# A change to a kernel

A Trainium2 kernel in Tile. Each change is traced through the code before it is run; then its result is given, and at the end why.

## The inputs

From the reference program:

~~~python
D_MODEL = 1024
BATCH = 1
SEQ = 512
DEPTH = 1
NSA_WIDTH = D_MODEL // 2
POOL_WIDTH = D_MODEL // 4
SGU_WIDTH = D_MODEL // 4
MIX_WIDTH = NSA_WIDTH + POOL_WIDTH + SGU_WIDTH
NSA_HEADS = 8
NSA_KV_GROUPS = 2
HEADS_PER_GROUP = NSA_HEADS // NSA_KV_GROUPS
HEAD_DIM = NSA_WIDTH // NSA_HEADS
KV_WIDTH = NSA_KV_GROUPS * HEAD_DIM
GATE_WIDTH = NSA_HEADS * 3
CMP_STRIDE = 16
CMP_LEN = 2 * CMP_STRIDE
CMP_HIDDEN = 2 * HEAD_DIM
SEL_BLOCK = 64
SEL_TOPK = 16
N_LOCAL_SEL = 2
SEL_RATIO = SEL_BLOCK // CMP_STRIDE
SEL_AGG = (1.0, 2.0, 2.0, 2.0, 1.0)
FORCE_SCORE = 1e9
WINDOW = 512
Q_BLOCK = 128
REL_BUCKETS = 32
REL_MAX_DIST = 1024
POOL_WINDOWS = (2, 4, 8, 16)
POOL_GROUPS = len(POOL_WINDOWS)
POOL_CH = POOL_WIDTH // POOL_GROUPS
SGU_GROUPS = 4
SGU_CH = SGU_WIDTH // SGU_GROUPS
SGU_CHUNK = 128
IN_WIDTHS = (NSA_WIDTH, KV_WIDTH, KV_WIDTH, KV_WIDTH, KV_WIDTH, KV_WIDTH, KV_WIDTH,
             GATE_WIDTH, POOL_WIDTH, SGU_WIDTH, SGU_WIDTH)
MEM_LEN = 256
def setup_inputs(seed: int = 0) -> dict:
    key = jax.random.key(seed)
    ks = iter(jax.random.split(key, 40))
    def nrm(shape, scale):
        return jax.random.normal(next(ks), shape, F32) * scale
    def gain(shape):
        return 1.0 + 0.1 * jax.random.normal(next(ks), shape, F32)
    L, D, H2 = DEPTH, D_MODEL, 2 * FFN_HIDDEN
    return {
        'x': nrm((BATCH, SEQ, D), 1.0),
        'mem': nrm((BATCH, MEM_LEN, D), 1.0),
        'rel_bias': nrm((REL_BUCKETS, NSA_HEADS), 0.2),
        'mix_norm_pre': gain((L, D)),
        'mix_norm_post': gain((L, D)),
        'w_in': nrm((L, D, IN_WIDTH), D ** -0.5),
        'cmp_pos': nrm((L, 2, CMP_LEN, HEAD_DIM), 0.1),
        'cmp_w1': nrm((L, 2, CMP_LEN, HEAD_DIM, CMP_HIDDEN), (CMP_LEN * HEAD_DIM) ** -0.5),
        'cmp_b1': nrm((L, 2, CMP_HIDDEN), 0.01),
        'cmp_w2': nrm((L, 2, CMP_HIDDEN, HEAD_DIM), CMP_HIDDEN ** -0.5),
        'cmp_b2': nrm((L, 2, HEAD_DIM), 0.01),
        'pool_w': nrm((L, POOL_GROUPS, POOL_CH, POOL_CH), POOL_CH ** -0.5),
        'pool_scale': gain((L, POOL_WIDTH)),
        'sgu_norm_g': gain((L, SGU_WIDTH)),
        'sgu_norm_b': nrm((L, SGU_WIDTH), 0.01),
        'sgu_w': nrm((L, SGU_GROUPS, SGU_CHUNK, SGU_CHUNK), SGU_CHUNK ** -0.5),
        'sgu_b': gain((L, SGU_GROUPS, SGU_CHUNK)),
        'w_out': nrm((L, MIX_WIDTH, D), MIX_WIDTH ** -0.5),
        'mem_norm_pre': gain((L, D)),
        'mem_norm_kv': gain((L, D)),
        'mem_norm_post': gain((L, D)),
        'w_mq': nrm((L, D, D), D ** -0.5),
        'w_mk': nrm((L, D, D), D ** -0.5),
        'w_mv': nrm((L, D, D), D ** -0.5),
        'w_mo': nrm((L, D, D), D ** -0.5),
        'ffn_norm_pre': gain((L, D)),
        'ffn_norm_post': gain((L, D)),
        'w_up': nrm((L, D, H2), D ** -0.5),
        'conv_w': nrm((L, CONV_WIDTH, H2), CONV_WIDTH ** -0.5),
        'conv_b': nrm((L, H2), 0.01),
        'w_down': nrm((L, FFN_HIDDEN, D), FFN_HIDDEN ** -0.5),
    }
def setup_inputs(seed=0):
    import zlib
    import numpy as np
    out = dict(_drawn_inputs(seed))
    spreads = {}
    factors = {'cmp_b1': 23.272, 'cmp_b2': 8.0, 'sgu_norm_b': 8.0, 'conv_b': 8.0}
    for name, (base, spread) in spreads.items():
        noise = np.random.default_rng([zlib.crc32(name.encode()), seed]).standard_normal(out[name].shape)
        drawn = base * np.exp(spread * noise) if base else spread * noise
        out[name] = __import__('jax').numpy.asarray(drawn.astype(out[name].dtype))
    for name, factor in factors.items():
        out[name] = (out[name] * factor).astype(out[name].dtype)
    return out
~~~

## The kernel

This version passes the check below. Parts that the changes do not touch are left out, as marked.

~~~python
import math
from contextlib import ExitStack
import numpy as np
import concourse.bass as bass
import concourse.tile as tile
from concourse import mybir
from concourse._compat import with_exitstack
F32 = mybir.dt.float32
F32R = mybir.dt.float32r
BF16 = mybir.dt.bfloat16
AF = mybir.ActivationFunctionType
OP = mybir.AluOpType
AX = mybir.AxisListType
PSUM = bass.MemoryType.PSUM
S, D, P = 512, 1024, 128
KT = D // P
TT = S // P
NH, HD = 8, 64
NCMP = S // 16 - 1
ML = 256
H2, FH = 5632, 2816
FT = FH // P
NBUCK = 32
XR = 640
EPS = 1e-6
BIG = 1e30
# ... lines 27 to 41 left out
def trunk_kernel(ctx, tc, x, mem, rel_bias, mix_norm_pre, mix_norm_post, w_in, cmp_pos, cmp_w1,
# ... lines 43 to 47 left out
    w_in, w_out, w_up, w_down = w_in[0], w_out[0], w_up[0], w_down[0]
    w_mq, w_mk, w_mv, w_mo = w_mq[0], w_mk[0], w_mv[0], w_mo[0]
    def pool_of(stack, name, bufs=1, **k):
        return stack.enter_context(tc.tile_pool(name=name, bufs=bufs, reuse_waits="tile", **k))
    def f(ap):
        return ap.bitcast(F32)
    def split(hi, lo, src, eng=None):
        lo_eng, hi_eng = eng if isinstance(eng, tuple) else (eng or nc.vector, None)
        return (nc.scalar.copy(hi, src) if hi_eng is None else hi_eng.tensor_copy(hi, src),
                lo_eng.tensor_tensor(lo, src, f(hi), OP.subtract))
# ... lines 58 to 62 left out
    def slot8(name, dt=F32):
        return mf.tile([P, 4, S], dt, name=name, tag="m8")
    def slot2(k, name, dt=F32):
        return mf.tile([P, S], dt, name=name, tag=f"m2{k}")
    def slot16(k, shape, name, dt=F32R):
        return rp.tile(shape, dt, name=name, tag=f"a{k}")
    ident = cst.tile([P, P], F32, name="ident")
    neghalf = cst.tile([P, 4], F32, name="neghalf")
    nc.vector.memset(neghalf, -0.5)
    tabA = cst.tile([P, P], F32, name="tabA")
    tabB = cst.tile([P, 89], F32, name="tabB")
    def small(name):
        return cst.tile([P, 4], F32, name=name, tag=name, bufs=4)
    def gain(dst, src):
        nc.sync.dma_start(dst, bass.AP(tensor=src.tensor, offset=src.offset, ap=[[0, P], [1, D]]))
        return dst
    def power(t, n):
        r = small("nr")[:, :n]
        nc.gpsimd.tensor_tensor(r, t, neghalf[:, :n], OP.pow)
        return r
    def norm_T(src, g, dst, i, junk, hn, pstile, parts=2):
        t = None
        for half in range(parts):
# ... lines 86 to 107 left out
    def post_first(o, g, y, junk):
        ss = small("ss")[:, 0:1]
        nc.scalar.activation(junk, o, AF.Square, accum_out=ss)
        t = small("nt2")[:, 0:1]
        nc.vector.tensor_scalar(t, ss, 1.0 / D, EPS, OP.mult, OP.add)
        nc.vector.tensor_tensor(y, o, g[:, 0:512], OP.mult)
        return t
    def post_second(o, g, y0, y1, t0, xs, junk, done=None):
        ss = small("s2")[:, 0:1]
        nc.scalar.activation(junk, o, AF.Square, accum_out=ss)
        nc.vector.tensor_tensor(y1, o, g[:, 512:1024], OP.mult)
        t = small("n2")[:, 0:1]
        nc.vector.scalar_tensor_tensor(t, ss, 1.0 / D, t0, OP.mult, OP.add)
        r = power(t, 1)
        for k, y in ((0, y0), (1, y1)):
            c = slice(k * 512, k * 512 + 512)
            nc.vector.scalar_tensor_tensor(xs[:, c], y, r, xs[:, c], OP.mult, OP.add)
            if done is not None:
                done(c)
    def raw_load(raw, parts, nk, half):
        ncol = sum(src.shape[1] for src in parts)
        rv = raw[:, :nk // 2 * ncol].rearrange("p (k c) -> p k c", k=nk // 2)
        c0 = 0
        for src in parts:
            w = src.shape[1]
            sr = src.rearrange("(k p) c -> p k c", p=P)
            nc.sync.dma_start(rv[:, :, c0:c0 + w], sr[:, half * nk // 2:(half + 1) * nk // 2, :])
            c0 += w
    def wload(parts, nk, ncol, pool=None, engs=(None, None), raws=None):
        pool = pool or wpool
        hi = pool.tile([P, 2048], F32R, name="wh")
        lo = pool.tile([P, 2048], F32R, name="wl")
        n = nk // 2 * ncol
        for half in range(2):
            raw = raws[half] if raws else wpool.tile([P, 1024], F32, name="wr", bufs=3)
            if not raws:
                raw_load(raw, parts, nk, half)
            split(hi[:, half * n:half * n + n], lo[:, half * n:half * n + n], raw[:, :n], engs[half])
        return (hi[:, :2 * n].rearrange("p (k c) -> p k c", k=nk),
                lo[:, :2 * n].rearrange("p (k c) -> p k c", k=nk))
    def mm3(o, lh, ll, rh, rl, first, last):
        nc.tensor.matmul(o, lh, rh, start=first, stop=False)
        nc.tensor.matmul(o, lh, rl, start=False, stop=False)
        nc.tensor.matmul(o, ll, rh, start=False, stop=last)
    def after(*insts):
        st = ExitStack()
        for i_ in insts:
            if i_ is not None:
                st.enter_context(tc.issue_after(i_.ins))
        return st
    FREE = (None,) * KT
    def chan(o, w, c0, act, h=None, pace=FREE):
        wh, wl = w
        ah, al = act
        hs = slice(None) if h is None else h
        for k in range(KT):
            with after(pace[k]):
                mm3(o, wh[:, k, c0:c0 + P], wl[:, k, c0:c0 + P], ah[:, hs, k, :], al[:, hs, k, :],
                    k == 0, k == KT - 1)
    def hv(o):
        return o.rearrange("p (h c) -> p h c", h=2)
    def chan_halves(jobs, act):
        for h in range(2):
            for o, w, c0 in jobs:
                chan(hv(o)[:, h], w, c0, act, h)
    def tokmm(o, act, i, w, kk, first, last, pace=FREE):
        h, c = i // 2, slice(i % 2 * P, i % 2 * P + P)
        for k in range(4):
            kt = kk * 4 + k
            with after(pace[k]):
                mm3(o, act[0][:, h, kt, c], act[1][:, h, kt, c], w[0][:, k, :], w[1][:, k, :],
                    first and k == 0, last and k == 3)
    def tokrow(o, act, i, ws, order, pace=FREE):
        for n, kk in enumerate(order):
            tokmm(o, act, i, ws[kk], kk, n == 0, n == 1, pace[n * 4:])
    def act_pair(pool, tag):
        return (pool.tile([P, 2, KT, 256], F32R, name=tag + "h", tag=tag + "h"),
                pool.tile([P, 2, KT, 256], F32R, name=tag + "l", tag=tag + "l"))
    mixn = slot8("mixn")
    mixs = [slot2(k, f"mixs{k}") for k in range(4)]
    hT = (slot16(0, [P, 2, KT, 256], "hTh"), slot16(1, [P, 2, KT, 256], "hTl"))
    with ExitStack() as at:
        att = pool_of(at, "att")
        ps = pool_of(at, "ps1", space=PSUM)
        def mm_tile():
            return ps.tile([P, S], F32, name="mm", tag="mm", bufs=2)
        def qk_tile(shape=(P, S)):
            return ps.tile(list(shape), F32, name="qk", tag="qk", bufs=3)
        def tp_tile():
            return ps.tile([P, 4, P], F32, name="tp", tag="tp", bufs=2)
        QA = [att.tile([P, 4, S], F32R, name=f"q{g}", tag=f"q{g}") for g in range(2)]
        Q = [QA[h // 4][:, h % 4, :] for h in range(NH)]
        KHL = [att.tile([P, 2, 2, S], F32R, name=f"khl{g}", tag=f"khl{g}") for g in range(2)]
        KH, KL = [k[:, 0] for k in KHL], [k[:, 1] for k in KHL]
        V = att.tile([P, TT, 2, 2, P], F32R, name="vall")
        KC = att.tile([P, 608], F32R, name="kc")
        CB = att.tile([P, NH, 32], F32, name="cb")
        scr2 = tc.dram_tile([NH, 16, XR // 16], F32, name="fscr2")
        VC = [att.tile([P, 4, P], F32R, name=f"vc{g}") for g in range(2)]
        G = att.tile([P, TT, 24], F32, name="gates")
        gx = att.tile([P, TT, 24], F32, name="gx")
        pc = att.tile([P, 2, 17], F32, name="pc")
        scr = tc.dram_tile([NH, XR], F32, name="fscr")
        with ExitStack() as p0:
            xp = pool_of(p0, "xp")
            xt = [xp.tile([P, D], F32, name=f"xt{i}") for i in range(TT)]
            grow = xp.tile([1, D], F32, name="grow")
            ones = xp.tile([1, P], F32, name="ones")
            nc.vector.memset(ones, 1.0)
            nc.scalar.dma_start(grow, mix_norm_pre)
            raws = [[xp.tile([P, D], F32, name=f"raw{a}{b}") for b in range(2)] for a in range(2)]
# ... lines 219 to 228 left out
            idi = xp.tile([P, P], mybir.dt.int32, name="idi")
            nc.gpsimd.iota(idi, pattern=[[1, P]], base=0, channel_multiplier=-1)
            nc.vector.tensor_scalar(ident, idi, 0.0, None, op0=OP.is_equal)
            junk = xp.tile([P, D], BF16, name="junk")
            gpre = [qk_tile(), ps.tile([P, S], F32, name="av", tag="av", bufs=1)]
            for half in range(2):
                nc.tensor.matmul(gpre[half], ones, grow[:, half * 512:half * 512 + 512], start=True, stop=True)
            def norm0(i):
                norm_T(xt[i], gpre, hT, i, junk,
                       lambda k: xp.tile([P, 512], F32, name="hn", tag="hn", bufs=2), tp_tile, 1)
            norm0(0)
            norm0(1)
            pl = (nc.gpsimd, nc.gpsimd)
            w_c = wload(c_parts, KT, 256, engs=pl, raws=raws[0])
            for i in range(2, TT):
                norm0(i)
            w_k = wload(k_parts, KT, 256, engs=pl, raws=raws[1])
            smA = xp.tile([P, P], F32, name="smA")
            smB = xp.tile([89, P], F32, name="smB")
# ... lines 248 to 257 left out
            oh = xp.tile([64, XR], F32, name="oh")
            q.dma_start(oh, onehot)
            q.dma_start(pc, pconst)
            rb = xp.tile([64, 32], F32, name="rb")
# ... lines 262 to 264 left out
            rbn = xp.tile([64, 32], F32, name="rbn")
            nc.vector.tensor_scalar(rbn[0:32], rb[0:32], -1.0, None, OP.mult)
            nc.vector.tensor_copy(rbn[32:64], rb[32:64])
            for tab, sm, n in ((tabA, smA, P), (tabB, smB, 89)):
                pt = tp_tile().rearrange("p a b -> p (a b)")
                nc.tensor.transpose(pt[:, :n], sm[:n, :], ident[:n, :n])
                nc.vector.tensor_copy(tab[:, :n], pt[:, :n])
            fs = xp.tile([32, XR], F32, name="fs")
            for a, b in ((0, 512), (512, XR)):
                pf = tp_tile().rearrange("p a b -> p (a b)")[:32, :b - a]
                nc.tensor.matmul(pf, rbn, oh[:, a:b], start=True, stop=True)
                nc.vector.tensor_copy(fs[:, a:b], pf)
            nc.gpsimd.dma_start(scr, fs[:NH])
            fs2 = xp.tile([32, 16, XR // 16], F32, name="fs2")
            nc.vector.tensor_copy(fs2.rearrange("p b k -> p k b"), fs.rearrange("p (k b) -> p k b", b=16))
            nc.gpsimd.dma_start(scr2, fs2[:NH])
            s2 = scr2 if isinstance(scr2, bass.AP) else scr2[:]
            for h in range(NH):
                nc.gpsimd.dma_start(CB[:, h, :], bass.AP(tensor=s2.tensor, offset=s2.offset + h * XR,
                                                       ap=[[1, 8], [XR // 16, 16], [1, 32]]))
            nc.vector.memset(f(KC), 0.0)
        def q_load(g, pool=None):
            return wload([w_in[:, g * 256:(g + 1) * 256]], KT, 256, pool,
                         engs=(None, None if g else nc.gpsimd))
        def q_proj(g, w, pace=FREE * 2):
            for t in range(2):
                o = mm_tile()
                chan(hv(o), w, t * P, hT, None, pace[t * KT:])
                for s in range(2):
                    qh = Q[g * 4 + t * 2 + s]
                    src = o[s * 64:(s + 1) * 64, :]
                    nc.scalar.activation(qh[0:64, :], src, AF.Copy, scale=-0.125)
                    nc.vector.scalar_tensor_tensor(qh[64:128, :], src, -0.125, f(qh[0:64, :]),
                                                   OP.mult, OP.subtract)
        with ExitStack() as p1:
            cp = pool_of(p1, "cp")
            jobs = [(mm_tile(), w_c, 0), (mm_tile(), w_c, P), (qk_tile(), w_k, 0), (qk_tile(), w_k, P)]
            chan_halves(jobs, hT)
            w_q = q_load(0, cp)
            bk = []
            for kind in range(2):
                o = jobs[kind][0]
                b = cp.tile([P, 16, 2, NCMP], F32, name=f"bk{kind}")
                bk.append(b)
                for g in range(2):
                    for par in range(2):
                        src = o[g * 64:(g + 1) * 64, :]
                        src = bass.AP(tensor=src.tensor, offset=src.offset + par,
                                      ap=[src.ap[0], [2, 16], [16, NCMP]])
                        pos = tabA[par * 64:(par + 1) * 64, kind * 16:kind * 16 + 16]
                        nc.vector.tensor_tensor(
                            b[par * 64:(par + 1) * 64, :, g, :], src,
                            pos[:, :, None].to_broadcast([64, 16, NCMP]), OP.add)
            for br in range(2):
                o = jobs[2 + br][0]
                for g in range(2):
                    src = o[g * 64:(g + 1) * 64, :]
                    for r in range(2):
                        nc.scalar.copy(KH[g][r * 64:r * 64 + 64, br, :], src)
                    for r in range(2):
                        rr = slice(r * 64, r * 64 + 64)
                        nc.vector.tensor_tensor(KL[g][rr, br, :], src, f(KH[g][rr, br, :]), OP.subtract)
            hid = []
            for kind in range(2):
                w1 = []
                w1s = cmp_w1[0, kind].rearrange("(m two) d e -> (two d) m e", two=2)
                for m in range(2):
                    t_ = cp.tile([P, 1024], F32, name=f"w1_{kind}{m}")
                    nc.sync.dma_start(t_.rearrange("p (m e) -> p m e", m=8), w1s[:, m * 8:m * 8 + 8, :])
                    w1.append(t_)
                po = mm_tile()[:, :2 * NCMP]
                for m in range(16):
                    nc.tensor.matmul(po, w1[m // 8][:, m % 8 * P:m % 8 * P + P],
# ... lines 338 to 341 left out
                if kind == 0:
                    h = cp.tile([P, 2, 32], F32, name="hk")
# ... lines 344 to 346 left out
                else:
                    for g in range(2):
                        h = cp.tile([P, 4, 32], F32, name=f"hv{g}")
# ... lines 350 to 354 left out
            w2k = cp.tile([P, P], F32, name="w2k")
            for j in range(2):
                nc.sync.dma_start(w2k[:, j * 64:(j + 1) * 64], cmp_w2[0, 0])
            w2v = cp.tile([P, 64], F32, name="w2v")
            nc.sync.dma_start(w2v, cmp_w2[0, 1])
            b2v = cp.tile([P, 64], F32, name="b2v")
            b2a = cmp_b2[0, 1:2, :]
            nc.sync.dma_start(b2v, bass.AP(tensor=b2a.tensor, offset=b2a.offset, ap=[[0, P], [1, 64]]))
            bm = cp.tile([P, 4], F32, name="bm")
            nc.vector.memset(bm, 0.0)
            for h in range(4):
                nc.vector.memset(bm[32 * h:32 * h + 32, h:h + 1], 1.0)
            po = mm_tile()[:, :64]
            nc.tensor.matmul(po, w2k, hid[0].rearrange("p g c -> p (g c)"), start=True, stop=True)
            kc = cp.tile([P, 2, 32], F32, name="kc")
            nc.vector.tensor_scalar(kc, po.rearrange("p (g c) -> p g c", g=2), tabB[:, 88:89], None, OP.add)
            for g in range(2):
                split(KC[:, 96 + 256 * g:128 + 256 * g], KC[:, 224 + 256 * g:256 + 256 * g], kc[:, g])
            for g in range(2):
                po = mm_tile()[:, :64]
                nc.tensor.matmul(po, hid[1 + g].rearrange("p h c -> p (h c)"), w2v, start=True, stop=True)
                vt = cp.tile([P, 64], F32, name=f"vt{g}")
                nc.vector.tensor_tensor(vt, po, b2v, OP.add)
                vb = cp.tile([P, 4, 64], F32, name=f"vb{g}")
                nc.vector.tensor_tensor(vb, vt[:, None, :].to_broadcast([P, 4, 64]),
                                        bm[:, :, None].to_broadcast([P, 4, 64]), OP.mult)
                split(VC[g][:, :, 0:64], VC[g][:, :, 64:128], vb)
            q_proj(0, w_q)
            ws = [wload([w_in[kk * 512:kk * 512 + 512, 896:1024],
                         w_in[kk * 512:kk * 512 + 512, 1152:1304]], 4, 280, engs=(nc.gpsimd, nc.gpsimd))
                  for kk in range(2)]
            for i in range(TT):
                o = mm_tile()
                tokrow(o[:, :280], hT, i, ws, (0, 1))
                src = o[:, :256].rearrange("p (b g d) -> p b g d", b=2, g=2)
                nc.scalar.copy(V[:, i, :, :, 0:64], src)
                nc.vector.tensor_tensor(V[:, i, :, :, 64:128], src, f(V[:, i, :, :, 0:64]), OP.subtract)
                nc.vector.tensor_copy(gx[:, i, :], o[:, 256:280])
            nc.scalar.activation(G, gx, AF.Exp, scale=-1.0)
            nc.vector.tensor_scalar(G, G, 1.0, None, OP.add)
            nc.vector.reciprocal(G.rearrange("p a b -> p (a b)"), G.rearrange("p a b -> p (a b)"))
        with ExitStack() as p2:
            pp = pool_of(p2, "pp", 2)
            GV = G.rearrange("p i (h b) -> p i h b", b=3)
            sa_ = scr if isinstance(scr, bass.AP) else scr[:]
            MT, PC = {}, {}
            def load_bias(g):
                for p_ in range(2):
                    m = pp.tile([P, 2, S], F32, name="mbias", tag="mbias", bufs=2)
                    nc.sync.dma_start(m, bass.AP(tensor=sa_.tensor, offset=sa_.offset + (4 * g + 2 * p_) * XR,
                                                 ap=[[1, P], [XR, 2], [1, S]]))
                    MT[g, p_] = m
            def cmp_attention(g):
                ct = qk_tile()
                for h in range(4):
                    for hl in range(2):
                        c0 = 256 * g + 128 * hl + 96 - 32 * h
                        nc.tensor.matmul(ct, KC[:, c0:c0 + P], Q[g * 4 + h],
                                         start=h + hl == 0, stop=h + hl == 4)
                sc = pp.tile([P, TT, 4, 32], F32, name="sc", bufs=1)
                cs = sc.rearrange("p i h c -> p (i h c)")
                nc.scalar.copy(cs, ct)
                pcs = qk_tile((P, TT, P))
                for i in range(TT):
                    nc.tensor.transpose(pcs[:, i, :], cs[:, i * P:(i + 1) * P], ident)
                pcs = pcs.rearrange("p i (h c) -> p i h c", h=4)
                nc.gpsimd.memset(sc, BIG)
                for i in range(TT):
                    n = min(8 * i + 7, NCMP)
                    mb = CB[:, g * 4:g * 4 + 4, 8 * i + 7 - n:8 * i + 7][:, :, ::-1]
                    nc.vector.tensor_tensor(sc[:, i, :, :n], pcs[:, i, :, :n], mb, OP.add)
                nm = pp.tile([P, 16], F32, name="nm")
                scf = sc.rearrange("p i h c -> p (i h) c")
                nc.vector.tensor_reduce(nm, scf, AX.X, OP.min)
                nc.vector.tensor_scalar(nm, nm, 1e29, None, OP.min)
                nc.vector.tensor_tensor(scf, scf, nm[:, :, None].to_broadcast([P, 16, 32]), OP.subtract)
                nc.scalar.activation(sc, sc, AF.Exp, scale=-1.0)
                sm = pp.tile([P, TT, 4], F32, name="sms")
                smf = sm.rearrange("p i h -> p (i h)")
                nc.vector.tensor_reduce(smf, scf, AX.X, OP.add)
                nc.vector.tensor_scalar(smf, smf, 1.0, None, OP.max)
                nc.vector.reciprocal(smf, smf)
                nc.vector.tensor_tensor(sm, sm, GV[:, :, g * 4:g * 4 + 4, 0], OP.mult)
                nc.vector.tensor_tensor(scf, scf, smf[:, :, None].to_broadcast([P, 16, 32]), OP.mult)
                pt = tp_tile()
                for i in range(TT):
                    nc.tensor.transpose(pt[:, i, :], sc[:, i].rearrange("p h c -> p (h c)"), ident)
                PC[g] = (pp.tile([P, TT, P], F32R, name="pch", tag="pch", bufs=1),
                         pp.tile([P, TT, P], F32R, name="pcl", tag="pcl", bufs=1))
                split(PC[g][0], PC[g][1], pt)
            steps, AV = [], {}
            def scores(i, g, hp):
                n = P * (i + 1)
                nm = pp.tile([P, 2, 2], F32, name="anm", bufs=3)
                sm = pp.tile([P, 2, 2], F32, name="asm", bufs=3)
                pr = []
                for h_ in range(2):
                    hh = g * 4 + hp * 2 + h_
                    lq = Q[hh][:, i * P:(i + 1) * P]
                    pb = pp.tile([P, 2, S], F32, name="pb", bufs=6)
                    pr.append(pb)
                    ob = []
                    if i < 2:
                        o = qk_tile((P, 2, n))
                        nc.tensor.matmul(o, lq, KH[g][:, :, :n], start=True, stop=False)
                        nc.tensor.matmul(o, lq, KL[g][:, :, :n], start=False, stop=True)
                        ob = [o[:, 0, :], o[:, 1, :]]
                    else:
                        for br in range(2):
                            o = qk_tile((P, n))
                            nc.tensor.matmul(o, lq, KH[g][:, br, :n], start=True, stop=False)
                            nc.tensor.matmul(o, lq, KL[g][:, br, :n], start=False, stop=True)
                            ob.append(o)
                    for br in range(2):
                        mb = MT[g, hp][:, h_, 0:n][:, ::-1]
                        nc.vector.tensor_tensor_reduce(pb[:, br, :n], ob[br], mb, 1.0, BIG,
                                                       OP.add, OP.min, accum_out=nm[:, h_, br:br + 1])
                        nc.scalar.activation(pb[:, br, :n], pb[:, br, :n], AF.Exp,
                                             bias=nm[:, h_, br:br + 1], scale=-1.0,
                                             accum_out=sm[:, h_, br:br + 1])
                smf = sm.rearrange("p h b -> p (h b)")
                nc.vector.tensor_scalar(smf, smf, 1.0, None, OP.max)
                nc.vector.reciprocal(smf, smf)
                for h_ in range(2):
                    hh = g * 4 + hp * 2 + h_
                    for br in range(2):
                        nc.gpsimd.tensor_scalar(pr[h_][:, br, :n], pr[h_][:, br, :n], sm[:, h_, br:br + 1],
                                                GV[:, i, hh, 1 + br:2 + br], OP.mult, OP.mult)
                return pr
            def values(i, g, hp, pr):
                if hp == 0:
                    AV[g] = ps.tile([P, 4, P], F32, name="av", tag="av", bufs=1)
                av = AV[g]
                for j in range(i + 1):
                    pt = tp_tile()
                    for br in range(2):
                        for h_ in range(2):
                            tr = nc.tensor.transpose(pt[:, br * 2 + h_, :],
                                                     pr[h_][:, br, j * P:(j + 1) * P], ident)
                    steps.append(tr)
                    th = pp.tile([P, 4 * P], F32R, name="pth")
                    tl = pp.tile([P, 4 * P], F32R, name="ptl")
                    split(th, tl, pt.rearrange("p h q -> p (h q)"))
                    ao = av[:, 2 * hp:2 * hp + 2, :]
                    for br in range(2):
                        lv = V[:, j, br, g, :]
                        c = slice(br * 256, br * 256 + 256)
                        nc.tensor.matmul(ao, lv, th[:, c], start=(hp == 0 and j == 0 and br == 0), stop=False,
                                         skip_group_check=True)
                        nc.tensor.matmul(ao, lv, tl[:, c], start=False, stop=False, skip_group_check=True)
                if hp == 0:
                    return
                for h in range(4):
                    for w_ in PC[g]:
                        nc.tensor.matmul(av[:, h, :], VC[g][:, h, :], w_[:, i, :], start=False,
                                         stop=(h == 3 and w_ is PC[g][1]), skip_group_check=True)
                at_ = pp.tile([P, 4, P], F32, name="avt", tag="avt", bufs=1)
                nc.scalar.copy(at_, av)
                for s in range(2):
                    nc.vector.tensor_tensor(mixn[s * 64:s * 64 + 64, 2 * g:2 * g + 2, i * P:(i + 1) * P],
                                            at_[0:64, s::2, :], at_[64:128, s::2, :], OP.add)
            def attention(i, g):
                for hp in range(2):
                    values(i, g, hp, scores(i, g, hp))
            def spread(a, b, n):
                at = [a + (b - a) * k / n for k in range(n)]
                return [steps[min(int(20 * u), len(steps) - 1)] if u > 0 else None for u in at]
            def tp4():
                return mm_tile().rearrange("p (a b) -> p a b", a=4)
            def q_one():
                q_proj(1, q_load(1), spread(0, 0.6, 16))
                load_bias(1)
            sp = pool_of(p2, "sp")
            sgg = sp.tile([P, 256], F32, name="sgg")
            sgb = sp.tile([P, 256], F32, name="sgb")
            wsg, wsT = [mixs[k].rearrange("p (h s) -> p h s", h=4) for k in (2, 3)]
            uv = sp.tile([P, TT, 512], F32, name="uv")
            vn = uv[:, :, 256:512]
            def sgu_ws():
                for t_, s_ in ((sgg, sgu_norm_g), (sgb, sgu_norm_b)):
                    nc.sync.dma_start(t_, bass.AP(tensor=s_.tensor, offset=s_.offset, ap=[[0, P], [1, 256]]))
                nc.sync.dma_start(wsg, sgu_w[0].rearrange("h t s -> t h s"))
                nc.gpsimd.affine_select(wsg, wsg, pattern=[[0, 4], [-1, P]], compare_op=OP.is_ge, fill=0.0,
                                        base=0, channel_multiplier=1)
                pt = tp_tile()
                for h in range(4):
                    nc.tensor.transpose(pt[:, h, :], wsg[:, h, :], ident)
                nc.scalar.copy(wsT, pt)
            def sgu_in():
                ws = [wload([w_in[kk * 512:kk * 512 + 512, 1560:2072]], 4, 512, engs=(None, nc.gpsimd))
                      for kk in range(2)]
                for i in range(TT):
                    o = mm_tile()
                    tokrow(o, hT, i, ws, (0, 1))
                    nc.scalar.copy(uv[:, i, :], o)
            def pool_in():
                w = wload([w_in[:, 1304:1560]], KT, 256, engs=(nc.gpsimd, nc.gpsimd))
                pace = spread(0.6, 1.0, 16)
                for t in range(2):
                    o = mm_tile()
                    chan(hv(o), w, t * P, hT, None, pace[t * KT:])
                    nc.scalar.copy(mixs[t], o)
            def sgu_gate():
                nc.scalar.activation(uv, uv, AF.Gelu_apprx_tanh)
                mv = sp.tile([P, TT, 2], F32, name="mv")
                st = sp.tile([P, TT, 6], F32, name="st")
# ... lines 561 to 563 left out
                vr = sp.tile([P, TT], F32, name="vr")
                nc.vector.tensor_scalar(vr, mv[:, :, 1], EPS, None, OP.add)
                rs = power(vr, TT)
                for i in range(TT):
                    nc.vector.tensor_scalar(vn[:, i, :], vn[:, i, :], mv[:, i, 0:1], rs[:, i:i + 1],
                                            OP.subtract, OP.mult)
                nc.gpsimd.tensor_tensor(vn, vn, sgg[:, None, :].to_broadcast([P, TT, 256]), OP.mult)
                nc.gpsimd.tensor_tensor(vn, vn, sgb[:, None, :].to_broadcast([P, TT, 256]), OP.add)
            def sgu_mix():
                for h in range(4):
                    ov = mm_tile()[:, :256].rearrange("p (n c) -> p n c", n=TT)
                    c = slice(h * 64, (h + 1) * 64)
                    nc.tensor.matmul(ov, wsT[:, h, :], vn[:, :, c], start=True, stop=True)
                    nc.vector.scalar_tensor_tensor(uv[:, :, c], ov, tabA[:, 36 + h:37 + h], uv[:, :, c],
                                                   OP.add, OP.mult)
                for c in range(2):
                    pt = tp4()
                    for i in range(TT):
                        nc.tensor.transpose(pt[:, i, :], uv[:, i, c * P:(c + 1) * P], ident)
                    nc.scalar.copy(mixs[2 + c], pt.rearrange("p a b -> p (a b)"))
            def pool_mix():
                pw = sp.tile([P, 2, P], F32, name="pw")
                nc.gpsimd.memset(pw, 0.0)
                for gi in range(4):
                    r = (gi % 2) * 64
                    nc.sync.dma_start(pw[r:r + 64, gi // 2, r:r + 64], pool_w[0, gi])
                sa, sb = [sp.tile([P, 16 + S], F32, name=n_) for n_ in ("sa", "sb")]
                for z in (sa, sb):
                    nc.gpsimd.memset(z[:, 0:16], 0.0)
                ptmp = sp.tile([P, 16], F32, name="ptmp")
                def shift_add(dst, a_, d, r):
                    nc.gpsimd.tensor_tensor(dst[r, 16:], a_[r, 16:], a_[r, 16 - d:16 + S - d], OP.add)
                hip = slice(64, P)
                allp = slice(0, P)
                for t in range(2):
                    pf = mixs[t]
                    nc.gpsimd.tensor_tensor(sa[:, 17:], pf[:, 1:], pf[:, :S - 1], OP.add)
                    nc.gpsimd.tensor_copy(sa[:, 16:17], pf[:, 0:1])
                    if t == 1:
                        shift_add(sb, sa, 2, allp)
                        shift_add(sa, sb, 4, allp)
                    shift_add(sb, sa, 8 if t else 2, hip)
                    nc.vector.tensor_copy(sa[hip, 16:], sb[hip, 16:])
                    nc.vector.tensor_tensor(ptmp, sa[:, 16:32], pc[:, t, 1:17], OP.mult)
                    nc.vector.tensor_tensor(sb[:, 16:32], ptmp, pf[:, 0:16], OP.subtract)
                    nc.vector.scalar_tensor_tensor(sb[:, 32:], sa[:, 32:], pc[:, t, 0:1], pf[:, 16:],
                                                   OP.mult, OP.subtract)
                    o = mm_tile()
                    nc.tensor.matmul(o, pw[:, t, :], sb[:, 16:], start=True, stop=True)
                    nc.scalar.activation(mixs[t], o, AF.Identity, scale=tabA[:, 34 + t:35 + t])
            def mem_rows():
                mt = att.tile([P, 2, D], F32, name="mt", tag="q0")
                gk = att.tile([P, 2, D], F32, name="gk", tag="khl0")
                gain(gk[:, 0], mem_norm_kv)
                for i in range(2):
                    nc.sync.dma_start(mt[:, i], mem[i * P:(i + 1) * P, :])
                    norm_T(mt[:, i], gk[:, 0], mn, i, gk[:, 1, 0:512],
                           lambda k: mt[:, i, k * 512:k * 512 + 512], tp4)
            mn2 = slot16(0, [P, 2, 1, KT, ML], "mn")
            km2 = slot16(1, [P, 2, KT, ML], "km")
            mn = (mn2[:, 0], mn2[:, 1])
            km = (km2[:, 0], km2[:, 1])
            def mem_keys():
                for c in range(4):
                    w = wload([w_mk[:, c * 256:(c + 1) * 256]], KT, 256, engs=(nc.gpsimd, None))
                    o = mm_tile()
                    for t in range(2):
                        chan(o[:, t * 256:(t + 1) * 256], w, t * P, mn, 0)
                    ov = o.rearrange("p (t m) -> p t m", t=2)
                    split(km[0][:, 2 * c:2 * c + 2, :], km[1][:, 2 * c:2 * c + 2, :], ov)
            load_bias(0)
            cmp_attention(0)
            attention(0, 0)
            attention(1, 0)
            attention(2, 0)
            attention(3, 0)
            sgu_in()
            q_one()
            cmp_attention(1)
            sgu_ws()
            pool_in()
            attention(0, 1)
            mem_rows()
            attention(1, 1)
            sgu_gate()
            attention(2, 1)
            attention(3, 1)
            pool_mix()
            sgu_mix()
            mem_keys()
    xpool = pool_of(ctx, "xpool")
    bact = pool_of(ctx, "bact")
    xt = [xpool.tile([P, D], F32, name=f"xr{i}") for i in range(TT)]
    for i in range(TT):
        nc.sync.dma_start(xt[i], x[i * P:(i + 1) * P, :])
    junk = xpool.tile([P, 512], BF16, name="junk2")
    ps = pool_of(ctx, "ps3", space=PSUM)
    def tb_tile():
        return ps.tile([P, 4, P], F32, name="tb", tag="tb", bufs=2)
    def mmb():
        return ps.tile([P, S], F32, name="mb", tag="mb", bufs=6)
    with ExitStack() as pm:
        gp = pool_of(pm, "gp")
        aact = pool_of(pm, "aact")
        def gtile(src):
            return gain(gp.tile([P, D], F32, name="gain", tag="gain", bufs=2), src)
        def mix_block(act, wsrc, gpo, gn, nxt, engs=(None, None)):
            ys = slot8("y")
            t0 = [None] * TT
            o4 = [mmb() for _ in range(TT)]
            for n, kk in enumerate((1, 0)):
                w = wload([wsrc[kk * 512:kk * 512 + 512, 0:512]], 4, 512, engs=engs)
                for i in range(TT):
                    tokmm(o4[i], act, i, w, kk, n == 0, n == 1)
            for i in range(TT):
                t0[i] = post_first(o4[i], gpo, ys[:, i, :], junk)
            ends = []
            with ExitStack() as px:
                wx = pool_of(px, "wx")
                ws_ = {kk: wload([wsrc[kk * 512:kk * 512 + 512, 512:1024]], 4, 512, wx if kk else None)
                       for kk in (1, 0)}
                for i in range(TT):
                    o = mmb()
                    prev = ends[i - 2][0] if i >= 2 else None
                    tokrow(o, act, i, ws_, (1, 0), FREE[:5] + (prev,) + FREE[:2])
                    post_second(o, gpo, ys[:, i, :], slot2(i % 2, "pn"), t0[i], xt[i], junk)
                    ends.append(norm_T(xt[i], gn, nxt, i, junk, lambda k: slot2(2 + k, "hn2"), tb_tile))
# ... lines 691 to 699 left out
        with ExitStack() as p3:
            mp = pool_of(p3, "mp")
            vmh = mp.tile([P, 2, D], F32R, name="vmh")
            vml = mp.tile([P, 2, D], F32R, name="vml")
            for half in range(2):
                ws = [wload([w_mv[kk * 512:kk * 512 + 512, half * 512:half * 512 + 512]], 4, 512)
                      for kk in range(2)]
                for i in range(2):
                    o = mmb()
                    tokrow(o, mn, i, ws, (0, 1))
                    c = slice(half * 512, half * 512 + 512)
                    split(vmh[:, i, c], vml[:, i, c], o)
            qmh, qml = act_pair(bact, "bact")
            def q_evac(o, ct):
                nc.scalar.activation(qmh[:, :, ct, :], hv(o), AF.Copy, scale=-1.0 / 16)
                nc.vector.scalar_tensor_tensor(qml[:, :, ct, :], hv(o), -1.0 / 16, f(qmh[:, :, ct, :]),
                                               OP.mult, OP.subtract)
            jobs = []
            for c in range(2):
                w = wload([w_mq[:, c * 256:(c + 1) * 256]], KT, 256)
                jobs += [(mmb(), w, 0), (mmb(), w, P)]
            chan_halves(jobs, h2)
            for ct, (o, _, _) in enumerate(jobs):
                q_evac(o, ct)
            for c in range(2, 4):
                w = wload([w_mq[:, c * 256:(c + 1) * 256]], KT, 256)
                for t in range(2):
                    o = mmb()
# ... lines 728 to 730 left out
            pball = slot16(0, [P, 4, 2, 2, ML], "pball", F32)
            units = [(half, hp) for half in range(2) for hp in range(2)]
            for u, (half, hp) in enumerate(units):
                pb = pball[:, u]
                nm = mp.tile([P, 2, 2], F32, name="mnm", tag="mnm", bufs=2)
                sm = mp.tile([P, 2, 2], F32, name="msm", tag="msm", bufs=2)
                for ii in range(2):
                    c = slice(ii * P, ii * P + P)
                    o = ps.tile([P, 2, ML], F32, name="mb", tag="mb", bufs=6)
                    for h_ in range(2):
                        for dt in range(2):
                            k = 2 * (hp * 2 + h_) + dt
                            mm3(o[:, h_, :], qmh[:, half, k, c], qml[:, half, k, c], km[0][:, k, :], km[1][:, k, :],
                                dt == 0, dt == 1)
                    nc.vector.tensor_reduce(nm[:, ii, :], o, AX.X, OP.min)
                    for h_ in range(2):
                        nc.scalar.activation(pb[:, ii, h_, :], o[:, h_, :], AF.Exp,
                                             bias=nm[:, ii, h_:h_ + 1], scale=-1.0,
                                             accum_out=sm[:, ii, h_:h_ + 1])
                    nc.vector.reciprocal(sm[:, ii, :], sm[:, ii, :])
                    for h_ in range(2):
                        nc.vector.tensor_scalar(pb[:, ii, h_, :], pb[:, ii, h_, :],
                                                                 sm[:, ii, h_:h_ + 1], None, OP.mult)
            for u, (half, hp) in enumerate(units):
                pb = pball[:, u]
                if u % 2:
                    pt4 = [slot2(k, "mpt", F32R) for k in range(4)]
                else:
                    p8 = slot8("mpt8", F32R)
                    pt4 = [p8[:, k, :] for k in range(4)]
# ... lines 761 to 766 left out
                for h_ in range(2):
                    h = hp * 2 + h_
                    o = ps.tile([P, 2, 256], F32, name="mb", tag="mb", bufs=6)
                    hc = slice(h_ * 256, h_ * 256 + 256)
# ... lines 771 to 779 left out
        wu = pool_of(rstack, "wu", 2, side="right")
        ends = mix_block(oT, w_mo, gtile(mem_norm_post), gtile(ffn_norm_pre), h3, (nc.gpsimd, nc.gpsimd))
    def post(o, a, nn):
        c = slot2(nn % 4, "cv")
        nc.scalar.activation(c, o, AF.Identity, bias=tabA[:, 40 + a:41 + a], scale=tabB[:, 44 + a:45 + a])
        nc.vector.scalar_tensor_tensor(c[:, 1:], o[:, :S - 1], tabB[:, a:a + 1], c[:, 1:], OP.mult, OP.add)
        nc.vector.scalar_tensor_tensor(c[:, 2:], o[:, :S - 2], tabA[:, 84 + a:85 + a], c[:, 2:],
                                       OP.mult, OP.add)
        return c
    def glu(cg, cvl, j):
        nc.scalar.activation(cg, cg, AF.Gelu_apprx_tanh)
        nc.vector.tensor_tensor(cvl, cg, cvl, OP.mult)
        split(gTh[:, j, :], gTl[:, j, :], cvl)
    def up_load(jp, b, pool=None):
        return wload([w_up[:, b * FH + jp * 256:b * FH + jp * 256 + 256]], KT, 256, pool)
# ... lines 795 to 804 left out
    gTh = fp.tile([P, FT, S], F32R, name="gTh")
    gTl = fp.tile([P, FT, S], F32R, name="gTl")
    gfin = gain(fp.tile([P, D], F32, name="gfin"), ffn_norm_post)
# ... lines 808 to 844 left out
_INS = ['x', 'mem', 'rel_bias', 'mix_norm_pre', 'mix_norm_post', 'w_in', 'cmp_pos', 'cmp_w1', 'cmp_b1',
# ... lines 846 to 848 left out
def kernel(**inputs):
# ... lines 850 to 853 left out
    def add(name, a):
        a = np.ascontiguousarray(a)
        arrays[f"in_{name}_dram"] = a
        args.append(nc.dram_tensor(f"in_{name}_dram", a.shape, mybir.dt.from_np(a.dtype),
                                   kind="ExternalInput").ap())
# ... lines 859 to 863 left out
    args.append(nc.dram_tensor("out_0_dram", (1, S, D), F32, kind="ExternalOutput").ap())
# ... lines 865 to 869 left out
~~~

## The check

Each version is built for the chip and then run in the instruction-level simulator with its race detector on. The run must end, and the outputs must be finite and agree with the reference within bounds. A version can fail by a data race, a semaphore race, a deadlock, NaN or inf, wrong values, a read of memory that it has not written, or a refusal by the build. The simulator fills memory that was never written with NaN and refuses most reads of bytes that still belong to an earlier tile. Tile gives a tile its slot at its first write; tiles of one tag take their slots in the order in which the code first writes them, while other ready work may be reordered; a deadlock over slots is found when the kernel is built. The race detector takes semaphore waits and drains, with what follows from them, as order. Queue order serves between TensorE's matmuls and transposes, except in the row-tile case below; on another engine it does not order a compute instruction's write after an earlier compute instruction's read, whatever the distance. It also counts as data races, when nothing orders them, two engines on one PSUM bank and 32-partition quadrant, reads included; two matmuls from different row tiles of one tiling mode into one bank and quadrant; and two Pool instructions in which different Q7 cores both read or both write the same 16 partitions, the cores being counted from each operand's start partition. A wait on an engine's compute instruction covers its earlier compute instructions. Most reads of SBUF or PSUM bytes last written under another tensor's name are refused, padding included.

## Change 1, to the kernel above

~~~diff
--- before.py
+++ after.py
@@ -380,19 +380,6 @@
                                         bm[:, :, None].to_broadcast([P, 4, 64]), OP.mult)
                 split(VC[g][:, :, 0:64], VC[g][:, :, 64:128], vb)
             q_proj(0, w_q)
-            ws = [wload([w_in[kk * 512:kk * 512 + 512, 896:1024],
-                         w_in[kk * 512:kk * 512 + 512, 1152:1304]], 4, 280, engs=(nc.gpsimd, nc.gpsimd))
-                  for kk in range(2)]
-            for i in range(TT):
-                o = mm_tile()
-                tokrow(o[:, :280], hT, i, ws, (0, 1))
-                src = o[:, :256].rearrange("p (b g d) -> p b g d", b=2, g=2)
-                nc.scalar.copy(V[:, i, :, :, 0:64], src)
-                nc.vector.tensor_tensor(V[:, i, :, :, 64:128], src, f(V[:, i, :, :, 0:64]), OP.subtract)
-                nc.vector.tensor_copy(gx[:, i, :], o[:, 256:280])
-            nc.scalar.activation(G, gx, AF.Exp, scale=-1.0)
-            nc.vector.tensor_scalar(G, G, 1.0, None, OP.add)
-            nc.vector.reciprocal(G.rearrange("p a b -> p (a b)"), G.rearrange("p a b -> p (a b)"))
         with ExitStack() as p2:
             pp = pool_of(p2, "pp", 2)
             GV = G.rearrange("p i (h b) -> p i h b", b=3)
@@ -434,6 +421,10 @@
                 nc.vector.tensor_reduce(smf, scf, AX.X, OP.add)
                 nc.vector.tensor_scalar(smf, smf, 1.0, None, OP.max)
                 nc.vector.reciprocal(smf, smf)
+                return sc, sm
+            def cmp_second(g, sc, sm):
+                scf = sc.rearrange("p i h c -> p (i h) c")
+                smf = sm.rearrange("p i h -> p (i h)")
                 nc.vector.tensor_tensor(sm, sm, GV[:, :, g * 4:g * 4 + 4, 0], OP.mult)
                 nc.vector.tensor_tensor(scf, scf, smf[:, :, None].to_broadcast([P, 16, 32]), OP.mult)
                 pt = tp_tile()
@@ -442,6 +433,20 @@
                 PC[g] = (pp.tile([P, TT, P], F32R, name="pch", tag="pch", bufs=1),
                          pp.tile([P, TT, P], F32R, name="pcl", tag="pcl", bufs=1))
                 split(PC[g][0], PC[g][1], pt)
+            def v_proj():
+                ws = [wload([w_in[kk * 512:kk * 512 + 512, 896:1024],
+                             w_in[kk * 512:kk * 512 + 512, 1152:1304]], 4, 280, engs=(nc.gpsimd, nc.gpsimd))
+                      for kk in range(2)]
+                for i in range(TT):
+                    o = mm_tile()
+                    tokrow(o[:, :280], hT, i, ws, (0, 1))
+                    src = o[:, :256].rearrange("p (b g d) -> p b g d", b=2, g=2)
+                    nc.scalar.copy(V[:, i, :, :, 0:64], src)
+                    nc.vector.tensor_tensor(V[:, i, :, :, 64:128], src, f(V[:, i, :, :, 0:64]), OP.subtract)
+                    nc.vector.tensor_copy(gx[:, i, :], o[:, 256:280])
+                nc.scalar.activation(G, gx, AF.Exp, scale=-1.0)
+                nc.vector.tensor_scalar(G, G, 1.0, None, OP.add)
+                nc.vector.reciprocal(G.rearrange("p a b -> p (a b)"), G.rearrange("p a b -> p (a b)"))
             steps, AV = [], {}
             def scores(i, g, hp):
                 n = P * (i + 1)
@@ -475,6 +480,9 @@
                 smf = sm.rearrange("p h b -> p (h b)")
                 nc.vector.tensor_scalar(smf, smf, 1.0, None, OP.max)
                 nc.vector.reciprocal(smf, smf)
+                return pr, sm
+            def gate(i, g, hp, pr, sm):
+                n = P * (i + 1)
                 for h_ in range(2):
                     hh = g * 4 + hp * 2 + h_
                     for br in range(2):
@@ -513,17 +521,18 @@
                 for s in range(2):
                     nc.vector.tensor_tensor(mixn[s * 64:s * 64 + 64, 2 * g:2 * g + 2, i * P:(i + 1) * P],
                                             at_[0:64, s::2, :], at_[64:128, s::2, :], OP.add)
-            def attention(i, g):
+            def attention(i, g, ahead={}):
                 for hp in range(2):
-                    values(i, g, hp, scores(i, g, hp))
+                    key = (i, g, hp)
+                    ps_ = ahead[key] if key in ahead else scores(*key)
+                    values(*key, gate(*key, *ps_))
             def spread(a, b, n):
                 at = [a + (b - a) * k / n for k in range(n)]
                 return [steps[min(int(20 * u), len(steps) - 1)] if u > 0 else None for u in at]
             def tp4():
                 return mm_tile().rearrange("p (a b) -> p a b", a=4)
             def q_one():
-                q_proj(1, q_load(1), spread(0, 0.6, 16))
-                load_bias(1)
+                q_proj(1, q_load(1))
             sp = pool_of(p2, "sp")
             sgg = sp.tile([P, 256], F32, name="sgg")
             sgb = sp.tile([P, 256], F32, name="sgb")
@@ -632,14 +641,18 @@
                     ov = o.rearrange("p (t m) -> p t m", t=2)
                     split(km[0][:, 2 * c:2 * c + 2, :], km[1][:, 2 * c:2 * c + 2, :], ov)
             load_bias(0)
-            cmp_attention(0)
-            attention(0, 0)
-            attention(1, 0)
+            ahead = {k: scores(*k) for k in ((0, 0, 0), (0, 0, 1), (1, 0, 0))}
+            cmp0 = cmp_attention(0)
+            v_proj()
+            cmp_second(0, *cmp0)
+            attention(0, 0, ahead)
+            attention(1, 0, ahead)
             attention(2, 0)
             attention(3, 0)
+            q_one()
             sgu_in()
-            q_one()
-            cmp_attention(1)
+            load_bias(1)
+            cmp_second(1, *cmp_attention(1))
             sgu_ws()
             pool_in()
             attention(0, 1)
~~~

### Trace

1. The diff, hunk by hunk.
 - p1 loses the V/gate projection: `ws`, four `mm` tiles, writes of `V`, `gx`, `G`.
 - `cmp_attention` is cut after the reciprocal and returns `sc, sm`; `cmp_second` does the gate multiply, transposes (tag `tp`) and `PC[g]`.
 - `v_proj` holds the removed block, now inside p2.
 - `scores` returns `pr, sm`; `gate` does the Pool multiply and returns `pr`.
 - `attention` takes a dict `ahead`.
 - `q_one` loses its pacing and `load_bias(1)`.
 - The driver runs three `scores` first, then `cmp_attention(0)`, `v_proj`, `cmp_second(0)`; `q_one` moves before `sgu_in`, and `load_bias(1)` after `sgu_in`.

2. Who writes `V`, `G` and `gx` before the first read? `v_proj()` is called before `cmp_second(0, *cmp0)`, which is the first reader of `GV`, and before `attention(0, 0, ahead)`, whose `gate` reads `GV` and whose `values` reads `V`. The ahead calls to `scores` read only `Q`, `KH`, `KL` and `MT`; the printed body has no `GV` left above `return pr, sm`. In `v_proj` trips i=0, 1 and 3 fill `V[:, i, :, :, 0:64]`, then `64:128`, then `gx[:, i, :]`, so all 128 columns and 24 gates exist. `GV` is a view taken before `G` is written, but a view reads no bytes. Every read follows its writer in the code.

3. Do names and returns line up? `ps_` is `(pr, sm)`; `gate(*key, *ps_)` becomes `gate(i, g, hp, pr, sm)`, which recomputes `n` and ends on the kept `return pr`; `values(*key, ...)` receives four arguments. `cmp_second` rebuilds `scf` and `smf` from the returned tiles. Its `sc[:, i].rearrange` is on the same tile, so it reads under the right name. The default `ahead={}` is never changed. This closes.

4. Slots for the ahead scores. Each call takes two `pb`; `bufs=6` gives exactly 3 x 2 = 6. `anm` and `asm` have `bufs=3`, one per call. The fourth call is `scores(1, 0, 1)`, made in `attention(1, 0, ahead)` at hp=1. Its `pb` number 7 takes the slot of `pr[0]` of (0,0,0). Are that tile's readers all earlier in the code? Its last readers are the transposes in `values(0,0,0)`, traced in `attention(0,0)`. `pb` number 8 needs the same call. `asm` number 4 needs `gate(0,0,0)`, also earlier. Does `gate(0,0,0)` need anything later than itself? It needs `G`, from `v_proj`, which takes no `pb`. No cycle. A fourth ahead call would have needed a slot held behind it, but there is none.

5. Middle and last trips: `attention(2,0)` calls `scores(2,0,0)` with `pb` 9 and 10, which take the slots of (0,0,1), read out in `attention(0,0)`. From there the alternation is one call, one release, up to `attention(3,1)`.

6. PSUM tags. `mm` 2, `qk` 3, `tp` 2, `av` 1: eight banks. Ahead trips allocate one `qk` per head, since i < 2: [P,2,128] for i=0 and [P,2,256] for i=1, the latter 512 fp32, one bank. Each is released after its two `tensor_tensor_reduce` reads, so six tiles pass through three slots, followed by `ct` and `pcs`. None needs `v_proj`. In each tile the KH matmul starts the group over the whole output and KL adds.

7. `sc` has `bufs=1` and stays live across `v_proj`. Can `v_proj` wait on it? Its splits are on Pool (`engs=(nc.gpsimd, nc.gpsimd)`), behind `nc.gpsimd.memset(sc, BIG)`. That memset waits for the four transposes, which wait for `ct`, which waits for `qk` slots freed by VectorE with `MT[0, p_]`. None of these waits for `v_proj`. The next `sc` is in `cmp_attention(1)`, after `cmp_second(0)` finished with the first. `sms` takes two slots and needs one. `pch` and `pcl`, `bufs=1`, are rewritten in `cmp_second(1)` after `values(3,0,1)` read the old pair. This closes.

8. `tp` order: `cmp_second(0)` first, then the `pt` of `values`. The former needs `G` through `sms`; `v_proj` uses `mm` and weight tiles only, so no `tp` waits on itself. `av` keeps its single slot: `AV[0]` is drained by `nc.scalar.copy(at_, av)` before the next i. Its `start` is still only on hp=0, j=0, br=0; by the Trainium skill on PSUM that clears the bits of the whole bank, and later matmuls without it overwrite clear columns and then add.

9. Weight tiles. The `wr` order is now `q_load(0)`, `v_proj`, `q_load(1)`, `sgu_in`, with three buffers, each freed by its split. The number of `wh`/`wl` slots is in left-out lines; `v_proj` holds two pairs at once, as the same block did in p1, and `w_c`/`w_k` have their last reader in `chan_halves`. `q_load(1)` then reuses slots whose readers, the `tokrow` calls, come earlier. `w_q` lies in `cp`, whose tiles have all their readers in p1. No added tile type or larger buffer appears, so space does not grow.

10. The bias. `mbias` has two slots, filled by `load_bias(0)`. `load_bias(1)` now comes after `attention(3,0)`, which includes the last readers of `MT[0, *]`. Its first reader, `scores(0,1,0)`, follows it. The last source element in a head row is 127 + 511 = 638, within 640.

11. Pacing. `q_one` now uses `FREE * 2`, 16 entries; `pace[t * KT:]` leaves 16 and 8, and `after` skips `None`. Could `pool_in` still index an empty `steps`? Group 0 appends 2 + 4 + 6 + 8 = 20, so indices 12 to 19 exist. Those are the transposes of i=3; they need `pb`, `tp`, `pth` and `V`, none held by `pool_in`. The edges point backwards in the code.

12. `Q[4..7]` are written by `q_one` before `cmp_attention(1)`. `hT` is read by `v_proj`, `q_one`, `sgu_in` and `pool_in`, all before `mem_rows` first writes `mn` in slot a0. `mt` and `gk` take `q0` and `khl0` after group 0 has ended. Engines and operands are unchanged: Pool in `gate` reads only SBUF `pr`, `sm` and `GV`, never PSUM.

13. Weighing: no fault was found. The riskiest new access is the run-ahead use of `pb`, closed by `bufs=6` against three calls of two tiles; next is `gate` reading `GV`, closed by `v_proj()` before `cmp_second`. The arithmetic is the same in another order. The remaining doubt is slot counts and builder behaviour in unprinted lines. The forecast is a pass.

Verdict before the run: it passes the check (chance of passing: 92 in 100).

### Result

The version passed the check.

## Why change 1 passed

A near version read memory that it had not written, or went out of bounds:

~~~text
RuntimeError: Attempt to read data for sbuf tensor gates_97 (id: 26) accessed memory that's uninitialized
~~~

From that version to this one:

~~~diff
--- before.py
+++ after.py
@@ -422,4 +422,8 @@
                 nc.vector.tensor_scalar(smf, smf, 1.0, None, OP.max)
                 nc.vector.reciprocal(smf, smf)
+                return sc, sm
+            def cmp_second(g, sc, sm):
+                scf = sc.rearrange("p i h c -> p (i h) c")
+                smf = sm.rearrange("p i h -> p (i h)")
                 nc.vector.tensor_tensor(sm, sm, GV[:, :, g * 4:g * 4 + 4, 0], OP.mult)
                 nc.vector.tensor_tensor(scf, scf, smf[:, :, None].to_broadcast([P, 16, 32]), OP.mult)
@@ -477,4 +481,7 @@
                 nc.vector.tensor_scalar(smf, smf, 1.0, None, OP.max)
                 nc.vector.reciprocal(smf, smf)
+                return pr, sm
+            def gate(i, g, hp, pr, sm):
+                n = P * (i + 1)
                 for h_ in range(2):
                     hh = g * 4 + hp * 2 + h_
@@ -515,8 +522,9 @@
                     nc.vector.tensor_tensor(mixn[s * 64:s * 64 + 64, 2 * g:2 * g + 2, i * P:(i + 1) * P],
                                             at_[0:64, s::2, :], at_[64:128, s::2, :], OP.add)
-            def attention(i, g, ahead=None):
+            def attention(i, g, ahead={}):
                 for hp in range(2):
-                    pr = ahead.get((i, g, hp)) if ahead else None
-                    values(i, g, hp, pr or scores(i, g, hp))
+                    key = (i, g, hp)
+                    ps_ = ahead[key] if key in ahead else scores(*key)
+                    values(*key, gate(*key, *ps_))
             def spread(a, b, n):
                 at = [a + (b - a) * k / n for k in range(n)]
@@ -635,6 +643,7 @@
             load_bias(0)
             ahead = {k: scores(*k) for k in ((0, 0, 0), (0, 0, 1), (1, 0, 0))}
-            cmp_attention(0)
+            cmp0 = cmp_attention(0)
             v_proj()
+            cmp_second(0, *cmp0)
             attention(0, 0, ahead)
             attention(1, 0, ahead)
@@ -644,5 +653,5 @@
             sgu_in()
             load_bias(1)
-            cmp_attention(1)
+            cmp_second(1, *cmp_attention(1))
             sgu_ws()
             pool_in()
~~~

The version could most easily have broken at the gates `G`. The change runs three `scores` calls and `cmp_attention(0)` before `v_proj()`, and `v_proj` is now the only writer of `G`. Both functions used to read `G` through `GV`: the Pool `tensor_scalar` on `pr`, and the VectorE multiply of `sm` by `GV[:, :, g * 4:g * 4 + 4, 0]`.

What keeps it right is the pair of cuts, `return sc, sm` and `return pr, sm`. They move both reads into `cmp_second` and `gate`. The driver calls `cmp_second(0, *cmp0)` and `attention(0, 0, ahead)` only after `v_proj()`.

The near version had the same early calls without the cuts, so both reads stood before the first write. Its message names `gates_97`, uninitialized. Which of the two reads raised it is not printed; the message names only the tensor.

The rule is the check's: a version can fail by a read of memory that it has not written. Code order decides it, since a read traced before any write has no writer to depend on. The original kernel was protected because its projection block stood in p1, ahead of all of p2. `V` was safe in both versions, being first read outside `v_proj` in `values`.

On a chip. No chip run of this version is shown, and a pass in the simulator leaves that open.

The trace in hindsight. The forecast was right, and step 2 decided it: `GV` no longer appears above either early return, and `v_proj()` precedes both remaining readers.

Step 7 is false in one detail: "Its splits are on Pool". `engs[half]` is `nc.gpsimd`, not a tuple, so `split` runs the hi part as `nc.scalar.copy` and only the lo subtraction on Pool. The no-cycle finding survives, since the ScalarE work traced ahead does not wait for `v_proj` either.

The other counts hold: six `pb`, eight banks, 638 within 640, 20 appended transposes, indices 12 to 19. Step 9 rested on left-out lines for the `wh`/`wl` slot count; the pass settles that the build found room and no slot deadlock.

To carry over. When consumers are hoisted above a producer in a Tile kernel, search each hoisted function for every read of the producer's outputs, views such as `GV` included, and check that each such read is split off to a call after the write.
